# Expert weight panels loaded and released in two halves: ring loads, PE gate/up and down matmuls, and new per-slot semaphores

A Trainium2 kernel in raw Bass, reviewed for correctness before it was run.

## The reference

~~~python
import math
import jax
import jax.numpy as jnp
from jax import lax
import numpy as np
D_MODEL = 1024
BATCH = 1
SEQ = 256
DEPTH = 2
HEAD_DIM = 64
MIX_HALF = D_MODEL // 2
SGU_GROUPS = 4
SGU_WIDTH = MIX_HALF
SGU_GROUP_DIM = SGU_WIDTH // SGU_GROUPS
CHUNK = 128
DIFF_HEADS = MIX_HALF // (2 * HEAD_DIM)
DIFF_QK = DIFF_HEADS * 2 * HEAD_DIM
DIFF_V = DIFF_HEADS * 2 * HEAD_DIM
Q_BLOCK = 128
DIL_PAIRS = ((128, 1), (512, 4), (2048, 16))
DIL_GROUPS = len(DIL_PAIRS)
DIL_HEADS = MIX_HALF // HEAD_DIM
DIL_WIDTH = DIL_HEADS * HEAD_DIM
WIN_BLOCK = 128
CONV_WIDTH = MIX_HALF
CONV_K = 31
EVEN_IN = 2 * SGU_WIDTH + 2 * DIFF_QK + DIFF_V
ODD_IN = 2 * DIL_GROUPS * DIL_WIDTH + DIL_WIDTH + 2 * CONV_WIDTH
MIX_OUT = SGU_WIDTH + DIFF_V
N_EVEN = (DEPTH + 1) // 2
N_ODD = DEPTH // 2
N_EXPERTS = 16
N_EXPERT_GROUPS = 4
EXPERTS_PER_GROUP = N_EXPERTS // N_EXPERT_GROUPS
TOP_K = 2
EXPERT_FF = D_MODEL // 2
RMS_EPS = 1e-6
LN_EPS = 1e-5
kernel_name = 'hybrid_sgu_diffattn_dilated_conformer_moe'
def rms_norm(x, g):
    xf = x.astype(jnp.float32)
    y = xf * lax.rsqrt(jnp.mean(xf * xf, axis=-1, keepdims=True) + RMS_EPS)
    return (y * g.astype(jnp.float32)).astype(x.dtype)
def layer_norm(x, g, b):
    xf = x.astype(jnp.float32)
    mu = jnp.mean(xf, axis=-1, keepdims=True)
    var = jnp.mean(jnp.square(xf - mu), axis=-1, keepdims=True)
    y = (xf - mu) * lax.rsqrt(var + LN_EPS)
    return (y * g.astype(jnp.float32) + b.astype(jnp.float32)).astype(x.dtype)
def alibi_slopes(n_heads):
    return 2.0 ** (-8.0 * jnp.arange(1, n_heads + 1, dtype=jnp.float32) / n_heads)
def split_cols(x, sizes):
    outs, start = [], 0
    for s in sizes:
        outs.append(x[..., start:start + s])
        start += s
    return outs
def spatial_gating(u, v, ln_g, ln_b, w_s, b_s):
    bsz, seq, _ = v.shape
    v = layer_norm(v, ln_g, ln_b).reshape(bsz, seq // CHUNK, CHUNK, SGU_GROUPS, SGU_GROUP_DIM)
    causal = jnp.tril(jnp.ones((CHUNK, CHUNK), dtype=bool))
    w = jnp.where(causal, w_s, jnp.zeros_like(w_s))
    mixed = jnp.einsum('gts,bcsgd->bctgd', w, v) + b_s.T[None, None, :, :, None]
    return u * mixed.reshape(bsz, seq, SGU_WIDTH)
def differential_attention(q, k, v, lam, subln_g, lam_init):
    bsz, n_heads, _, seq, dh = q.shape
    n_blk = seq // Q_BLOCK
    scale = dh ** -0.5
    slopes = alibi_slopes(n_heads)
    k_pos = jnp.arange(seq)
    q_blocks = jnp.moveaxis(q.reshape(bsz, n_heads, 2, n_blk, Q_BLOCK, dh), 3, 0)
    def one_block(args):
        q_blk, blk = args
        q_pos = blk * Q_BLOCK + jnp.arange(Q_BLOCK)
        dist = q_pos[:, None] - k_pos[None, :]
        bias = -slopes[:, None, None] * dist.astype(jnp.float32)
        s = jnp.einsum('bhmqd,bhmkd->bhmqk', q_blk, k, preferred_element_type=jnp.float32)
        s = jnp.where(dist >= 0, s * scale + bias[None, :, None], -jnp.inf)
        p = jax.nn.softmax(s, axis=-1)
        a = p[:, :, 0] - lam * p[:, :, 1]
        return jnp.einsum('bhqk,bhkd->bhqd', a.astype(v.dtype), v)
    out = lax.map(one_block, (q_blocks, jnp.arange(n_blk)))
    out = jnp.moveaxis(out, 0, 2).reshape(bsz, n_heads, seq, 2 * dh)
    out = rms_norm(out, subln_g) * (1.0 - lam_init)
    return out.transpose(0, 2, 1, 3).reshape(bsz, seq, n_heads * 2 * dh)
def dilated_window_attention(q, k, v, slopes, window, dilation):
    bsz, n_heads, seq, dh = q.shape
    steps = window // dilation
    n_sub = seq // dilation
    n_blk = -(-n_sub // WIN_BLOCK)
    pad = n_blk * WIN_BLOCK - n_sub
    def to_sub(t):
        return t.reshape(bsz, n_heads, n_sub, dilation, dh).transpose(0, 1, 3, 2, 4)
    qs = jnp.pad(to_sub(q), ((0, 0), (0, 0), (0, 0), (0, pad), (0, 0)))
    kv_pad = ((0, 0), (0, 0), (0, 0), (WIN_BLOCK, pad), (0, 0))
    ks = jnp.pad(to_sub(k), kv_pad)
    vs = jnp.pad(to_sub(v), kv_pad)
    blk_shape = (bsz, n_heads, dilation, n_blk, WIN_BLOCK, dh)
    q_b = qs.reshape(blk_shape)
    def band(t):
        prev = t[:, :, :, :n_blk * WIN_BLOCK].reshape(blk_shape)
        cur = t[:, :, :, WIN_BLOCK:].reshape(blk_shape)
        return jnp.concatenate([prev, cur], axis=-2)
    k_b, v_b = band(ks), band(vs)
    i = jnp.arange(WIN_BLOCK)[:, None]
    j = jnp.arange(2 * WIN_BLOCK)[None, :]
    dist = i + WIN_BLOCK - j
    key_pos = (jnp.arange(n_blk)[:, None, None] - 1) * WIN_BLOCK + j[None]
    valid = (dist >= 0) & (dist <= steps) & (key_pos >= 0)
    bias = -slopes[:, None, None] * dist.astype(jnp.float32)
    s = jnp.einsum('bhrnqd,bhrnkd->bhrnqk', q_b, k_b, preferred_element_type=jnp.float32) * dh ** -0.5
    s = jnp.where(valid, s + bias[None, :, None, None], -jnp.inf)
    m = jnp.max(s, axis=-1, keepdims=True)
    p = jnp.exp(s - m)
    den = jnp.sum(p, axis=-1)
    o = jnp.einsum('bhrnqk,bhrnkd->bhrnqd', p.astype(v.dtype), v_b, preferred_element_type=jnp.float32)
    o = (o / den[..., None]).astype(v.dtype)
    lse = m[..., 0] + jnp.log(den)
    o = o.reshape(bsz, n_heads, dilation, n_blk * WIN_BLOCK, dh)[:, :, :, :n_sub]
    o = o.transpose(0, 1, 3, 2, 4).reshape(bsz, n_heads, seq, dh)
    lse = lse.reshape(bsz, n_heads, dilation, n_blk * WIN_BLOCK)[..., :n_sub]
    lse = lse.transpose(0, 1, 3, 2).reshape(bsz, n_heads, seq)
    return o, lse
def even_mixer(h, w_in, w_out, ln_g, ln_b, w_s, b_s, lq1, lk1, lq2, lk2, subln_g, lam_init):
    bsz, seq, _ = h.shape
    proj = h @ w_in
    u, v, q, k, vd = split_cols(proj, (SGU_WIDTH, SGU_WIDTH, DIFF_QK, DIFF_QK, DIFF_V))
    a_out = spatial_gating(jax.nn.gelu(u), jax.nn.gelu(v), ln_g, ln_b, w_s, b_s)
    q = q.reshape(bsz, seq, DIFF_HEADS, 2, HEAD_DIM).transpose(0, 2, 3, 1, 4)
    k = k.reshape(bsz, seq, DIFF_HEADS, 2, HEAD_DIM).transpose(0, 2, 3, 1, 4)
    vd = vd.reshape(bsz, seq, DIFF_HEADS, 2 * HEAD_DIM).transpose(0, 2, 1, 3)
    f32 = jnp.float32
    lam = (jnp.exp(jnp.sum(lq1.astype(f32) * lk1.astype(f32)))
           - jnp.exp(jnp.sum(lq2.astype(f32) * lk2.astype(f32))) + lam_init)
    b_out = differential_attention(q, k, vd, lam, subln_g, lam_init)
    return jnp.concatenate([a_out, b_out], axis=-1) @ w_out
def odd_mixer(h, w_in, w_out, conv_w, conv_b, conv_ln_g, conv_ln_b):
    bsz, seq, _ = h.shape
    proj = h @ w_in
    qc, kc, vc, dc = split_cols(proj, (DIL_GROUPS * DIL_WIDTH, DIL_GROUPS * DIL_WIDTH, DIL_WIDTH, 2 * CONV_WIDTH))
    def group_heads(t):
        return t.reshape(bsz, seq, DIL_GROUPS, DIL_HEADS, HEAD_DIM).transpose(2, 0, 3, 1, 4)
    qg, kg = group_heads(qc), group_heads(kc)
    v = vc.reshape(bsz, seq, DIL_HEADS, HEAD_DIM).transpose(0, 2, 1, 3)
    slopes = alibi_slopes(DIL_HEADS)
    outs, lses = [], []
    for g, (window, dilation) in enumerate(DIL_PAIRS):
        o, lse = dilated_window_attention(qg[g], kg[g], v, slopes, window, dilation)
        outs.append(o)
        lses.append(lse)
    wts = jax.nn.softmax(jnp.stack(lses), axis=0)
    c_out = jnp.sum(wts[..., None].astype(v.dtype) * jnp.stack(outs), axis=0)
    c_out = c_out.transpose(0, 2, 1, 3).reshape(bsz, seq, DIL_WIDTH)
    a, gate = split_cols(dc, (CONV_WIDTH, CONV_WIDTH))
    glu = a * jax.nn.sigmoid(gate)
    conv = lax.conv_general_dilated(glu, conv_w[:, None, :], window_strides=(1,),
                                    padding=((CONV_K - 1, 0),),
                                    dimension_numbers=('NWC', 'WIO', 'NWC'),
                                    feature_group_count=CONV_WIDTH) + conv_b
    d_out = jax.nn.silu(layer_norm(conv, conv_ln_g, conv_ln_b))
    return jnp.concatenate([c_out, d_out], axis=-1) @ w_out
def grouped_moe(h, router_w, router_b, w_gu, w_down):
    bsz, seq, dm = h.shape
    t = h.reshape(bsz * seq, dm)
    probs = jax.nn.softmax((t @ router_w).astype(jnp.float32), axis=-1)
    sel = (probs + router_b.astype(jnp.float32)).reshape(-1, N_EXPERT_GROUPS, EXPERTS_PER_GROUP)
    grp_score = jnp.sum(lax.top_k(sel, TOP_K)[0], axis=-1)
    grp = jnp.argmax(grp_score, axis=-1)
    in_grp = jnp.sum(sel * jax.nn.one_hot(grp, N_EXPERT_GROUPS, dtype=jnp.float32)[:, :, None], axis=1)
    _, local = lax.top_k(in_grp, TOP_K)
    experts = grp[:, None] * EXPERTS_PER_GROUP + local
    p_top = jnp.take_along_axis(probs, experts, axis=-1)
    gates = p_top / jnp.sum(p_top, axis=-1, keepdims=True)
    gate_dense = jnp.sum(jax.nn.one_hot(experts, N_EXPERTS, dtype=jnp.float32) * gates[..., None], axis=1)
    gu = jnp.einsum('td,edf->etf', t, w_gu)
    g, u = split_cols(gu, (EXPERT_FF, EXPERT_FF))
    act = jax.nn.silu(g) * u * gate_dense.T[:, :, None].astype(t.dtype)
    y = jnp.einsum('etf,efd->td', act, w_down)
    return y.reshape(bsz, seq, dm)
def setup_inputs(seed: int = 0) -> dict:
    key = jax.random.key(seed)
    ks = jax.random.split(key, 28)
    def nrm(k, shape, s):
        return jax.random.normal(k, shape, jnp.float32) * s
    return {
        'x': nrm(ks[0], (BATCH, SEQ, D_MODEL), 1.0),
        'c': nrm(ks[1], (BATCH, D_MODEL), 1.0),
        'norm1_g': 1.0 + nrm(ks[2], (DEPTH, D_MODEL), 0.02),
        'norm2_g': 1.0 + nrm(ks[3], (DEPTH, D_MODEL), 0.02),
        'ada_w': nrm(ks[4], (DEPTH, D_MODEL, 6 * D_MODEL), 0.5 * D_MODEL ** -0.5),
        'ada_b': nrm(ks[5], (DEPTH, 6 * D_MODEL), 0.02),
        'ev_w_in': nrm(ks[6], (N_EVEN, D_MODEL, EVEN_IN), D_MODEL ** -0.5),
        'ev_w_out': nrm(ks[7], (N_EVEN, MIX_OUT, D_MODEL), MIX_OUT ** -0.5),
        'sgu_ln_g': 1.0 + nrm(ks[8], (N_EVEN, SGU_WIDTH), 0.02),
        'sgu_ln_b': nrm(ks[9], (N_EVEN, SGU_WIDTH), 0.02),
        'sgu_w': nrm(ks[10], (N_EVEN, SGU_GROUPS, CHUNK, CHUNK), 0.5 * CHUNK ** -0.5),
        'sgu_b': 1.0 + nrm(ks[11], (N_EVEN, SGU_GROUPS, CHUNK), 0.02),
        'lam_q1': nrm(ks[12], (N_EVEN, HEAD_DIM), 0.1),
        'lam_k1': nrm(ks[13], (N_EVEN, HEAD_DIM), 0.1),
        'lam_q2': nrm(ks[14], (N_EVEN, HEAD_DIM), 0.1),
        'lam_k2': nrm(ks[15], (N_EVEN, HEAD_DIM), 0.1),
        'diff_subln_g': 1.0 + nrm(ks[16], (N_EVEN, 2 * HEAD_DIM), 0.02),
        'od_w_in': nrm(ks[17], (N_ODD, D_MODEL, ODD_IN), D_MODEL ** -0.5),
        'od_w_out': nrm(ks[18], (N_ODD, MIX_OUT, D_MODEL), MIX_OUT ** -0.5),
        'conv_w': nrm(ks[19], (N_ODD, CONV_K, CONV_WIDTH), CONV_K ** -0.5),
        'conv_b': nrm(ks[20], (N_ODD, CONV_WIDTH), 0.02),
        'conv_ln_g': 1.0 + nrm(ks[21], (N_ODD, CONV_WIDTH), 0.02),
        'conv_ln_b': nrm(ks[22], (N_ODD, CONV_WIDTH), 0.02),
        'router_w': nrm(ks[23], (D_MODEL, N_EXPERTS), D_MODEL ** -0.5),
        'router_b': nrm(ks[24], (N_EXPERTS,), 0.01),
        'moe_w_gu': nrm(ks[25], (DEPTH, N_EXPERTS, D_MODEL, 2 * EXPERT_FF), D_MODEL ** -0.5),
        'moe_w_down': nrm(ks[26], (DEPTH, N_EXPERTS, EXPERT_FF, D_MODEL), EXPERT_FF ** -0.5),
        'final_g': 1.0 + nrm(ks[27], (D_MODEL,), 0.02),
    }
def reference(x, c, norm1_g, norm2_g, ada_w, ada_b, ev_w_in, ev_w_out, sgu_ln_g, sgu_ln_b,
              sgu_w, sgu_b, lam_q1, lam_k1, lam_q2, lam_k2, diff_subln_g, od_w_in, od_w_out,
              conv_w, conv_b, conv_ln_g, conv_ln_b, router_w, router_b, moe_w_gu, moe_w_down,
              final_g):
    bsz = x.shape[0]
    c_act = jax.nn.silu(c)
    for l in range(DEPTH):
        mod = (c_act @ ada_w[l] + ada_b[l]).reshape(bsz, 6, 1, D_MODEL)
        sh1, sc1, g1, sh2, sc2, g2 = (mod[:, i] for i in range(6))
        h = rms_norm(x, norm1_g[l]) * (1.0 + sc1) + sh1
        i = l // 2
        if l % 2 == 0:
            lam_init = 0.8 - 0.6 * math.exp(-0.3 * l)
            y = even_mixer(h, ev_w_in[i], ev_w_out[i], sgu_ln_g[i], sgu_ln_b[i], sgu_w[i], sgu_b[i],
                           lam_q1[i], lam_k1[i], lam_q2[i], lam_k2[i], diff_subln_g[i], lam_init)
        else:
            y = odd_mixer(h, od_w_in[i], od_w_out[i], conv_w[i], conv_b[i], conv_ln_g[i], conv_ln_b[i])
        x = x + g1 * y
        h = rms_norm(x, norm2_g[l]) * (1.0 + sc2) + sh2
        x = x + g2 * grouped_moe(h, router_w, router_b, moe_w_gu[l], moe_w_down[l])
    return rms_norm(x, final_g)
_drawn_inputs = setup_inputs
def setup_inputs(seed=0):
    import zlib
    import numpy as np
    out = dict(_drawn_inputs(seed))
    spreads = {}
    factors = {'norm1_g': 2.772,
     'sgu_ln_g': 28.604,
     'sgu_ln_b': 26.981,
     'sgu_b': 3.974,
     'lam_q2': 28.348,
     'diff_subln_g': 15.342,
     'conv_b': 11.891,
     'conv_ln_g': 38.944,
     'conv_ln_b': 72.084,
     'final_g': 29.616,
     'norm2_g': 3.149}
    for name, (base, spread) in spreads.items():
        noise = np.random.default_rng([zlib.crc32(name.encode()), seed]).standard_normal(out[name].shape)
        drawn = base * np.exp(spread * noise) if base else spread * noise
        out[name] = jnp.asarray(drawn.astype(out[name].dtype))
    for name, factor in factors.items():
        out[name] = (out[name] * factor).astype(out[name].dtype)
    return out
~~~

## The kernel before

This version passed the check below.

Parts that the change does not touch are left out, as marked.

~~~python
from contextlib import ExitStack
import concourse.bass as bass
from concourse import mybir
ALU = mybir.AluOpType
ACT = mybir.ActivationFunctionType
AX = mybir.AxisListType.X
F32 = mybir.dt.float32
F32R = mybir.dt.float32r
I32 = mybir.dt.int32
P = 128
D = 1024
KC = D // P
T = 2
PANELS = 7
POS = 16
SLOTS = 64
W = 512
BIG = 1e34
RMS_EPS, LN_EPS = 1e-6, 1e-5
LAM_INIT = 0.2
TAPS = 31
C_C, C_NG, C_ADAB, C_CONVB, C_CLG, C_CLB = 0, 8, 40, 136, 140, 144
C_CONVW = 148
C_SGUB = C_CONVW + 4 * TAPS
C_RW = C_SGUB + 4
C_ALL = C_RW + KC * 16
R_LNG, R_LNB, R_SUBG, R_LAM, R_RB = 0, 512, 1024, 1152, 1408
R_ALL = R_RB
EV_ORDER = [("v", 512), ("q", 1024), ("k", 1536), ("vd", 2048), ("u", 0)]
OD_ORDER = [("gate", 4096), ("a", 3584), ("v", 3072), ("q1", 512), ("k1", 2048), ("q2", 1024), ("k2", 2560),
            ("q0", 0), ("k0", 1536)]
QK_BUFFER = {"1": 0, "2": 1, "0": 0}
DENSE = 10
NATURAL = 3
SORTED = POS - NATURAL
BLOCK = [(0,), (1,), (2,), (3, 4), (5,), (5,), (6, 7)] + [(k,) for k in range(8, 14)] + [(14, 15)]
FIRST, SECOND = 4, 5
RANKS = [0, 1, 12, 2, 3, 6, 7, 8, 9, 10, 11, 4, 5]
SMALL = 6
BLOCKS = len(BLOCK)
RESIDUAL_AT = 6
# ... lines 42 to 54 left out
ROUTE_ROWS = [(0, 0), (0, 1), (0, 2), (0, 3), (1, 10), (1, 11)]
GROUPS = [(0, 2), (2, 6), (6, 10), (10, 14)]
FIRST_ROWS = [(0, 0, 2), (0, 1, 3)]
ROWS_AT = {0: [(1, 0, 2), (1, 1, 3)], 1: [(1, 2, 2), (1, 3, 3)]}
ROWS_AT.update({2 + n: [(2, n, 3)] for n in range(4)})
ROWS_AT.update({6 + n: [(3, n, 3)] for n in range(4)})
SLOTS_AT = {1: 2, 4: 3}
# ... lines 62 to 84 left out
Y_USES, T_USES = y_uses(), t_uses()
def y_at(l, *use):
    return l * len(Y_USES) + Y_USES.index(use) + 1
def h_at(l, *use):
    rows = [u for u in Y_USES if u[0] == "H"]
    return l * len(rows) + rows.index(use) + 1
def t_at(l, *use):
    return l * len(T_USES) + T_USES.index(use) + 1
FIRST_ADA = [0, 2, 1, 3]
PRE = [[("ada", 0), ("ada", 2), ("in", "v"), ("in", "q"), ("ada", 1), ("ada", 3), ("ada", 4), ("ada", 5), ("in", "k"),
# ... lines 95 to 99 left out
BODY = [body_items(True), body_items(False)]
PRE_AT = [0, len(PRE[0]) + len(BODY[0])]
BODY_AT = [PRE_AT[0] + len(PRE[0]), PRE_AT[1] + len(PRE[1])]
class Place:
    def __init__(self, at):
        self.slot = at % PANELS
        self.before = at // PANELS
        self.landed = 16 * (self.before + 1)
        self.done = self.before + 1
def pre_place(l, item):
    return Place(PRE_AT[l] + PRE[l].index(item))
FRONT_AT = [5, 5]
FRONT_FREE = [11, 23]
MERGED_AT = 3
FRONT_OF = {0: 0, 1: 1, 3: 1}
def body_place(l, item):
    return Place(BODY_AT[l] + BODY[l].index(item))
class Turn:
    def __init__(self):
        self.n = 0
    def value(self, k=0):
        return self.n + k
    def tick(self):
        self.n += 1
NORM_ROOT = [1, 6, 7, 9, 10]
ATT_PE = ["S0 F T0 S2 T1 A0 A1 F T2 S4 T3 A2 A3 F T4 T5 A4 A5 F".split(),
          "S0 F T0 S2 T1 A0 A1 F T2 S4 T3 A2 A3 F T4 T5 A4 A5 F".split()]
ATT_ACT = ["S0 S1 F T0 T1 S2 S3 F T2 T3 S4 S5 F T4 F T5 F".split(),
           "S0 S1 F T0 T1 S2 S3 T2 T3 S4 S5 F T4 T5".split()]
QUARTERS = [[0, 1, 2, 3], [0, 2, 1, 3]]
def att_fill(l, j):
    nh, nk, t = (4, P, 0) if j < 2 else (2, 2 * P, 1)
    if l == 0:
# ... lines 133 to 138 left out
def trunk(nc, x, cols, rows, router_b, ada_w, ev_w_in, ev_w_out, sgu_w, od_w_in, od_w_out, w_gu, w_down,
          final_g, out):
    ctx = ExitStack()
    with ctx:
        def sb(name, shape, dt=F32):
            return ctx.enter_context(nc.sbuf_tensor(name, shape, dt))
        def sem(name):
            return ctx.enter_context(nc.semaphore(name))
        ring = sb("ring", [P, PANELS, KC * W])
        xs = sb("xs", [P, T, D])
        xh = sb("xh", [P, T, D])
        with nc.sbuf_tensor("hT_r", [P, KC * T * P], F32R) as hT_r:
# ... lines 151 to 161 left out
        HEAD, TAIL = 7168, 5632
        with nc.sbuf_tensor("scr_r", [P, HEAD], F32R) as scr_r:
# ... lines 164 to 170 left out
        with nc.sbuf_tensor("tail", [P, TAIL], F32) as tail:
            pass
        bank = [ctx.enter_context(nc.psum_tensor(f"bank{b}", [P, 512], F32)) for b in range(8)]
# ... lines 174 to 252 left out
        ROW_BANK = [bank[b] for b in (4, 5, 7, 4, 4, 5)]
# ... lines 254 to 272 left out
        hg = [view(2048 + 2048 * k, 8, 4 * SLOTS) for k in range(2)]
        actT = [view(6144 + 256 * k, 2, P) for k in range(2)]
        front = [[view(o, KC * P) for o in (1024, 4096, 5120, 6144)],
                 [xh[:, 0, :], xh[:, 1, :], gb[:, 0, :], view(3072, KC * P)]]
# ... lines 277 to 284 left out
        rg = view(0, 6, 16, base=table)
        rgs = view(96, 5, 17, base=table)
        room = view(181, 16, base=table)
        rover = view(197, 2, 16, base=table)
        target = view(229, SORTED, base=table)
        router_pick = view(272, 16, base=table)
        router_sum = view(0, 2 * P)
        key, fuller = view(243, SORTED, base=table), view(257, SORTED, base=table)
        below, chosen = view(1536, SORTED, SORTED, base=hT_all), view(1732, SORTED, SORTED, base=hT_all)
        picked = view(0, 5, SORTED, SORTED, base=hT_all)
        fgrow = gb[:, 0, :]
        front_done, half_in = sem("front_done"), sem("half_in")
        front_in = [sem("front_in0"), sem("front_in1")]
        panel_in = [sem(f"panel_in{s}") for s in range(PANELS)]
        panel_done = [sem(f"panel_done{s}") for s in range(PANELS)]
        x_in, cols_in, rows_in, rb_in, fg_in, sguw_in = (sem(n) for n in (
            "x_in", "cols_in", "rows_in", "rb_in", "fg_in", "sguw_in"))
        out_sem = sem("out_stored")
        const_step, consts, dist_i, dist_done, sguw_masked = (sem(n) for n in (
            "const_step", "consts", "dist_i", "dist_done", "sguw_masked"))
        cact_ready = sem("cact_ready")
        modp_full, modp_out = sem("modp_full"), sem("modp_out")
        acc_out, row_sum, rows_added = (sem(n) for n in ("acc_out", "row_sum", "rows_added"))
        late_out = sem("late_out")
        router_part, router_out, pick_step = (sem(n) for n in ("router_part", "router_out", "pick_step"))
        quarter, xh_dve = sem("quarter"), sem("xh_dve")
        part_ready, acc_ready, half_ready = (sem(n) for n in ("part_ready", "acc_ready", "half_ready"))
        ada_step = sem("ada_step")
        dve_step = sem("dve_step")
        x_ready, ssq_ready, pow_done, xh_ready, xT_ready = (sem(n) for n in (
            "x_ready", "ssq_ready", "pow_done", "xh_ready", "xT_ready"))
# ... lines 316 to 350 left out
        out_v = [w[0].rearrange("(c p) m -> p c m", p=P) for w in (ev_w_out, od_w_out)]
        gu_v = [w_gu[l].rearrange("e (h p c) m -> h e p (c m)", h=2, p=P) for l in range(2)]
        dn_v = [w_down[l].rearrange("e (h p c) m -> e p h (c m)", h=2, p=P) for l in range(2)]
        def rows4(s):
            return ring[:, s, :].rearrange("p (c m) -> p c m", c=4)
        def rows2(s):
            return ring[:, s, :].rearrange("p (h m) -> p h m", h=2)
        def built(l, j):
            return (BLOCKS // 2) * l + j + 1
        def mapped(l, g):
            return len(GROUPS) * l + g + 1
        def split(l, b):
            return (BLOCKS - 1) * l + b + 1
        def nth(l, b):
            return BLOCKS * l + b + 1
        FILLS = [[("in", n, h) for n, _ in EV_ORDER for h in range(2)] + [("out", j, t) for j in range(2) for t in range(2)],
                 [("in", n, h) for n, _ in OD_ORDER for h in range(2)] + [("out", j, t) for j in range(2) for t in range(2)]]
        DVE_EMPTIES = [{0, 1}, {"a", 0, 1}]
        def emptied(l, f):
            mine = FILLS[l][f][1] in DVE_EMPTIES[l]
            n = sum((FILLS[l][g][1] in DVE_EMPTIES[l]) == mine for g in range(f + 1))
            return (fill_dve if mine else fill_act)[l], n
        def wait_fill(eng, l, f):
            pl = pre_place(l, FILLS[l][f][:2])
            eng.wait_ge(panel_done[pl.slot], pl.done)
        def fill_bank(f, l=1):
            return bank[f % 4] if l else bank[4 + f] if f < 2 else bank[(f - 2) % 4]
        block = ctx.enter_context(nc.Block())
        @block.sync
        def _(sp):
            def load(pl, dst, src, wait):
                if wait:
                    sp.wait_ge(panel_done[pl.slot], pl.before)
                sp.dma_start(dst, src).then_inc(panel_in[pl.slot], 16)
            def load_pre(l):
                offs = dict(EV_ORDER if l == 0 else OD_ORDER)
                for k, (kind, n) in enumerate(PRE[l]):
                    pl = Place(PRE_AT[l] + k)
                    if kind == "ada":
                        src = ada_v[l][n // 4, n % 4]
                    elif kind == "in":
                        src = (ev_v if l == 0 else od_v)[:, :, offs[n]:offs[n] + W]
                    else:
                        src = out_v[l][:, :, n * W:(n + 1) * W]
                    load(pl, panel(pl.slot), src, PRE_AT[l] + k >= PANELS)
                    if l == 0 and k == 4:
                        sp.dma_start(sgw, sgu_w[0].rearrange("g t s -> t g s")).then_inc(sguw_in, 16)
                    if l == 0 and k == 5:
                        sp.dma_start(row, rows.partition_broadcast(P)).then_inc(rows_in, 16)
                        sp.dma_start(rb_row[:, :], router_b.partition_broadcast(P)).then_inc(rb_in, 16)
            def load_front(l, n, expert):
                src = gu_v[l][1, expert]
                for c in range(4):
                    sp.dma_start(front[n][c], src[:, c * D:(c + 1) * D]).then_inc(front_in[n], 16)
            def load_body(l):
                e = {k: k for k in range(NATURAL)}
                for at, (kind, k) in enumerate(BODY[l]):
                    if at == FRONT_AT[l]:
                        sp.wait_ge(turn_free, FRONT_FREE[l])
                        load_front(l, 0, 0)
                    if l == 1 and at == MERGED_AT:
                        sp.wait_ge(merged, 1)
                        for r in range(4):
                            for t in range(T):
                                o = 64 * (r % 2) + 32 * t
                                sp.dma_start(og_token[r::4, t, :], og_class[o:o + 32, r // 2, :]).then_inc(og_turned, 16)
                    if (kind, k) == ("X", NATURAL):
                        sp.wait_ge(lo_ready, 4 * (l + 1))
                        sp.wait_ge(row_sum, 4 + 2 * l)
                        load_front(l, 1, 1)
                    if (kind, k) == ("D", NATURAL):
                        sp.wait_ge(front_done, 3 * l + 2)
                        load_front(l, 1, e[NATURAL])
                    pl = body_place(l, (kind, k))
                    if kind == "A":
                        load(pl, panel(pl.slot), ada_v[1][k // 4, k % 4], True)
                        continue
                    if k not in e:
                        if k == NATURAL:
                            sp.wait_ge(order_ready, l + 1)
                        e[k] = sp.value_load(order[0:1, k:k + 1], min_val=0, max_val=POS - 1)
                    if kind == "D" and k in BLOCK[-1]:
                        if k == BLOCK[-1][0]:
                            places = [body_place(l, (kind, i)) for i in BLOCK[-1]]
                            continue
                        e_last = [e[i] for i in BLOCK[-1]]
                        for pl, ee in zip(places, e_last):
                            sp.wait_ge(panel_done[pl.slot], pl.before)
                            sp.dma_start(rows2(pl.slot)[:, 0:1, :], dn_v[l][ee][:, 0:1, :]).then_inc(half_in, 16)
                        for pl, ee in zip(places, e_last):
                            sp.dma_start(rows2(pl.slot)[:, 1:2, :], dn_v[l][ee][:, 1:2, :])\
                              .then_inc(panel_in[pl.slot], 16)
                        continue
                    if kind == "D":
                        load(pl, rows2(pl.slot), dn_v[l][e[k]], True)
                    else:
                        load(pl, ring[:, pl.slot, :], gu_v[l][0 if kind == "X" else 1, e[k]], True)
            def overflow(l):
                sp.wait_ge(flag_ready, l + 1)
                over = sp.value_load(flag[0:1, l:l + 1])
                with sp.If(over > 0):
                    end = BODY_AT[l] + len(BODY[l])
                    for at in range(end - PANELS, end):
                        sp.wait_ge(panel_done[at % PANELS], at // PANELS + 1)
                    with sp.Fori(0, POS) as e:
                        sp.wait_ge(ov_pe[l], e * 20 + 1)
                        sp.dma_start(ring[:, 0, :], gu_v[l][0, e]).then_inc(ov_in[l], 16)
                        sp.dma_start(ring[:, 1, :], gu_v[l][1, e]).then_inc(ov_in[l], 16)
                        sp.dma_start(rows2(2), dn_v[l][e]).then_inc(ov_in[l], 16)
                    sp.wait_ge(ov_pe[l], 20 * POS)
            sp.dma_start(col[:, :], cols).then_inc(cols_in, 16)
            for l in range(2):
                load_pre(l)
# ... lines 464 to 466 left out
        def _(pool):
# ... lines 468 to 479 left out
            for v in range(8):
                pool.memset(nslope[:, 0, v:v + 1], -(2.0 ** (-2 * (v // 2 + 1))))
                last = pool.memset(nslope[:, 1, v:v + 1], -(2.0 ** -(v + 1)))
            last.then_inc(half_step, 1)
            for c in range(4):
                pool.wait_ge(half_step, 2 * c + 1)
# ... lines 486 to 502 left out
            def root(n):
                to, of = roots[n]
                pool.wait_ge(pow_asked, n + 1)
                pool.tensor_tensor(to, of, minus_half.to_broadcast([P, of.shape[1]]), ALU.pow).then_inc(pow_done, 1)
            root(0)
            pool.wait_ge(sguw_in, 16)
# ... lines 509 to 528 left out
        def _(pe):
# ... lines 530 to 534 left out
            def give(which, ins):
                ins.then_inc(turn_full if which is turn else misc_full, 1)
                which.tick()
            def transposes(blocks, which=None, rows_=P):
                which = which or turn
                b = bank[6] if which is turn else bank[7]
# ... lines 541 to 580 left out
            def ada_sum(acc, pl):
                take(misc)
                pe.wait_ge(panel_done[pl.slot], pl.done)
                ins = column_sums(bank[7], 0, acc, ones[:, 0:1])
                give(misc, ins)
            def column_sums(b, at, acc, one):
                for m in range(4):
                    for g in range(0, P, 32):
# ... lines 589 to 591 left out
            def row_products(b, pl):
                pe.wait_ge(panel_in[pl.slot], pl.landed)
                for c in range(KC):
                    g = 32 * (c % 4)
                    ins = pe.matmul(b[g:g + 32, :], cact[:, c:c + 1].to_broadcast([P, 32]), panel(pl.slot)[:, c, :],
                                    start=(c < 4), stop=(c >= 4), skip_group_check=True)
                ins.then_inc(panel_done[pl.slot], 1)
            def ada_row(n):
                if n:
# ... lines 601 to 631 left out
            def gate_rows(l, s, halves=(0, 1)):
                for h in halves:
# ... lines 634 to 638 left out
                    give(misc, ins)
            def fill(l, f, part=None):
                p = f // 2
                kind, name, _ = FILLS[l][f]
# ... lines 643 to 654 left out
                if f % 2 == 0:
                    pe.wait_ge(panel_in[pl.slot], pl.landed)
                first_c = 4 * half + (2 if part == 1 else 0)
                for c in range(first_c, first_c + (4 if part is None else 2)):
# ... lines 659 to 676 left out
                if f % 2 == 1 and part != 0:
                    ins.then_inc(panel_done[pl.slot], 1)
            def attention(l, g, between):
                base = DENSE * l
# ... lines 681 to 776 left out
            def out_rows(j, t):
                pl = pre_place(1, ("out", j))
                w = panel(pl.slot)
                for c in range(4):
                    ins = pe.matmul(fill_bank(18 + 2 * j + t)[:, :], mixT[:, c, t * P:(t + 1) * P], w[:, c, :],
                                    start=False, stop=(c == 3), skip_group_check=True)
                ins.then_inc(*((panel_done[pl.slot], 1) if t else (out_half, 1)))
            def even():
                base = 0
# ... lines 786 to 789 left out
                def late_sums():
# ... lines 791 to 794 left out
                    pl = pre_place(0, ("ada", 10))
                    pe.wait_ge(panel_done[pl.slot], pl.done)
                    give(misc, column_sums(bank[7], 8, acc_of(10), ones[:, 0:1]))
                def spatial():
# ... lines 799 to 840 left out
            def odd():
# ... lines 842 to 848 left out
                F = lambda f, part=None: (lambda: fill(1, f, part))
# ... lines 850 to 903 left out
            def route(l):
# ... lines 905 to 932 left out
                give(misc, ins)
                if l == 0:
                    keep_busy(1, bank[0])
                    next_row_sum(3)
                else:
                    pe.wait_ge(rows_added, 2)
                    gate_row2(1)
            def gather(b, ccs, slots, w):
                for c, cc in enumerate(ccs):
                    for t in range(T):
                        for x_part in (x_hi, x_lo):
                            ins = pe.matmul(b[:, c * w:(c + 1) * w], x_part[:, t, cc * P:(cc + 1) * P],
                                            slots[:, t, 0:w], start=(t == 0 and x_part is x_hi),
                                            stop=(t == T - 1 and x_part is x_lo))
                return ins
            def gate_up(b, h, ws, first, last):
                r, done = SLOTS // len(ws), []
                for c in range(4):
                    for m in range(2):
                        for i, w in enumerate(ws):
                            o = 64 * m + r * i
                            wm = w(c).rearrange("p (u m f) -> p u m f", u=2, m=2)[:, :, m, :]
                            ins = pe.matmul(b[o:o + r, :].rearrange("p (u f) -> p u f", u=2), h[:, c, r * i:r * i + r], wm,
                                            start=(first and c == 0), stop=(last and c == 3), skip_group_check=True)
                            if c == 3 and m == 1:
                                done.append(ins)
                return done
            def chunk_of(slot):
                return lambda c: rows4(slot)[:, c, :]
            def act_T(b, act):
                for jj in range(2):
                    ins = pe.transpose(b[:, jj * P:(jj + 1) * P], act[:, jj::2], ident[:, :])
                return ins
            def down(b, aT, ws, ccs=range(4)):
                r, done = SLOTS // len(ws), []
                for cc in ccs:
                    for m in range(2):
                        for i, w in enumerate(ws):
                            o, a = 64 * m + r * i, 64 * (cc // 2) + r * i
                            ins = pe.matmul(b[o:o + r, :], aT[:, cc % 2, a:a + r], w[:, cc, W * m:W * m + W],
                                            start=(cc == 0), stop=(cc == 3), skip_group_check=True)
                            if cc == 3 and m == 1:
                                done.append(ins)
                return done
            def slots_T(b, p, ks):
                for k in ks:
                    for t in range(T):
                        o = (2 * k + t) * P
                        ins = pe.transpose(b[:, o:o + P], p[:, t, k * P:(k + 1) * P], ident[:, :])
                return ins
            def scatter_part(p, k, y, t, m, first, last):
                r = slice(64 * m, 64 * m + 64)
                return pe.matmul(bank[4 + 2 * t + m][:, :], p[r, k, t * P:(t + 1) * P], y[r, :], start=first, stop=last,
                                 skip_group_check=True)
            def experts(l):
                def fill_y(*use):
                    if y_at(l, *use) > 1:
# ... lines 990 to 995 left out
                def rows(g, n, k):
                    if n == 0:
                        pe.wait_ge(p_built, mapped(l, g))
                    b = (fill_y if k == 2 else fill_t)("H", g, n)
                    gather(b, chunks(g, n), pcur[g % 2], width(g)).then_inc(h_full if k == 2 else t_full, 1)
                def rows_there(g, half):
                    for gg, n, k in sum(ROWS_AT.values(), FIRST_ROWS):
                        if gg == g and chunks(g, n)[0] // 4 == half:
                            pe.wait_ge(*((y_free, y_at(l, "H", g, n)) if k == 2 else (t_free, t_at(l, "H", g, n))))
                def rows_of(b):
                    for g, n, k in ROWS_AT.get(b, []):
                        rows(g, n, k)
                def up(b, half):
                    g = group_of(b)
                    in_front = b in FRONT_OF and half == 1
                    places = [body_place(l, ("XY"[half], k)) for k in BLOCK[b][1 if in_front else 0:]]
                    for pl in places:
                        pe.wait_ge(panel_in[pl.slot], pl.landed)
                    if in_front:
                        pe.wait_ge(front_in[FRONT_OF[b]], {0: 64 * (l + 1), 1: 128 * l + 64, 3: 128 * l + 128}[b])
                    if half == 0 and b >= 2:
                        pe.wait_ge(act_ready, nth(l, b - 2))
                    if b == GROUPS[g][0]:
                        rows_there(g, half)
                    o = SLOTS * (b - GROUPS[g][0])
                    done = gate_up(bank[b % 2], hg_of[g][:, 4 * half:4 * half + 4, o:o + SLOTS],
                                   ([lambda c: front[FRONT_OF[b]][c]] if in_front else [])
                                   + [chunk_of(pl.slot) for pl in places], half == 0, half == 1)
                    if b != FIRST:
                        for ins, pl in zip(done[1 if in_front else 0:], places):
                            ins.then_inc(panel_done[pl.slot], 1)
                    elif half == 1:
                        done[0].then_inc(first_done, 1)
                    if in_front:
                        done[0].then_inc(front_done, 1)
                def turn_act(b):
                    pe.wait_ge(act_ready, nth(l, b))
                    act_T(fill_t("T", b), act_t[b % 2]).then_inc(t_full, 1)
                def result(b):
                    places = [body_place(l, ("D", k)) for k in BLOCK[b]]
                    pe.wait_ge(t_free, t_at(l, "T", b))
                    to, ws, ccs = fill_y("D", b), [rows4(pl.slot) for pl in places], range(4)
                    if b == BLOCKS - 1:
                        pe.wait_ge(half_in, 32 * (l + 1))
                        down(to, actT[b % 2], ws, range(2))
                        ccs = range(2, 4)
                    for pl in places:
                        pe.wait_ge(panel_in[pl.slot], pl.landed)
                    done = down(to, actT[b % 2], ws, ccs)
                    for ins, pl in zip(done, places):
                        ins.then_inc(first_done if b == FIRST else panel_done[pl.slot], 1)
                def scatter(b):
                    if l == 0 and b == 0:
                        pe.wait_ge(rows_added, 1)
                    if b % 2 == 0:
                        pe.wait_ge(t_free, t_at(l, "PT", b // 2))
                    if b < BLOCKS - 1:
                        pe.wait_ge(y_lo_ready, split(l, b))
                        for t in range(T):
                            for y in (y_hi, y_lo):
                                for m in range(2):
                                    scatter_part(pt_one[b // 2 % 2], b % 2, y[b % 2], t, m,
                                                 b == 0 and y is y_hi, False)
                        return
# ... lines 1060 to 1096 left out
            def overflow(l, over):
                with pe.If(over > 0):
                    pe.wait_ge(ssq_ready, 2 * l + 3)
                    pe.wait_ge(tail_free, 3 * (l + 1))
                    with pe.Fori(0, POS) as e:
                        d = e * 24
                        with pe.Fori(0, 24, 6) as q:
                            at = d + q
                            pe.wait_ge(ov_dve[l], at + 2)
                            slots_T(bank[3], pg[0], range(1))
                            gather(bank[2], range(KC), pcur[0], SLOTS).then_inc(ov_pe[l], 1)
                            pe.wait_ge(ov_dve[l], at + 3)
                            pe.wait_ge(ov_in[l], e * 48 + 48)
                            gate_up(bank[0], hg[0][:, 0:4, 0:SLOTS], [chunk_of(0)], True, False)
                            gate_up(bank[0], hg[0][:, 4:8, 0:SLOTS], [chunk_of(1)], False, True)[0].then_inc(ov_pe[l], 1)
                            pe.wait_ge(ov_dve[l], at + 4)
                            act_T(bank[3], act_t[0]).then_inc(ov_pe[l], 1)
                            pe.wait_ge(ov_dve[l], at + 5)
                            down(bank[2], actT[0], [rows4(2)])[0].then_inc(ov_pe[l], 1)
                            pe.wait_ge(ov_dve[l], at + 6)
                            for t in range(T):
                                for m in range(2):
# ... lines 1119 to 1143 left out
        def _(act):
            turn = Turn()
            def turn_copy(dst, n):
                act.wait_ge(turn_full, turn.value(1))
                turn.tick()
                act.activation(dst, n, ACT.Copy).then_inc(turn_free, 1)
            def square(ph, k):
                t, j = (k % 2, k // 2) if ph % 2 else (k // 2, k % 2)
# ... lines 1152 to 1220 left out
            def even():
# ... lines 1222 to 1243 left out
                def late_row_out(j):
                    pl = pre_place(0, ("ada", j))
                    act.wait_ge(panel_done[pl.slot], pl.done)
                    act.activation(acc_of(j), bank[j // 2 % 2][:, :], ACT.Copy).then_inc(late_out, 1)
                def gelu_table():
# ... lines 1249 to 1330 left out
            def row_out(n):
                l, a = ROUTE_ROWS[n]
                pl = body_place(l, ("A", a))
                act.wait_ge(panel_done[pl.slot], pl.done)
                act.activation(acc_experts[n % 4], ROW_BANK[n][:, :], ACT.Copy).then_inc(acc_out, 1)
            def route(l):
# ... lines 1337 to 1344 left out
            def experts(l):
                def rows_in_place(g, n, k):
# ... lines 1347 to 1351 left out
                    ins.then_inc(y_free if k == 2 else t_free, 1)
                def turn_out(kind, n, dst, w):
                    act.wait_ge(t_full, t_at(l, kind, n))
                    act.activation(dst.rearrange("p a b -> p (a b)")[:, 0:w], bank[3][:, 0:w], ACT.Copy).then_inc(t_free, 1)
                def rows_of(b):
                    for g, n, k in ROWS_AT.get(b, []):
# ... lines 1358 to 1361 left out
                for b in range(BLOCKS):
# ... lines 1363 to 1371 left out
                    else:
                        if b in FRONT_OF:
                            act.wait_ge(front_done, 3 * l + list(FRONT_OF).index(b) + 1)
                        for k in BLOCK[b][1 if b in FRONT_OF else 0:]:
                            pl = body_place(l, ("Y", k))
                            act.wait_ge(panel_done[pl.slot], pl.done)
                    act.activation(sil[b % 2], bank[b % 2][:, 0:256], ACT.Silu).then_inc(sil_ready, 1)
                    if b == 0:
# ... lines 1380 to 1420 left out
        def _(dve):
# ... lines 1422 to 1431 left out
            def ada_acc(a, pl, blocks=range(KC)):
                w = panel(pl.slot)
                for c in blocks:
                    if c == 0:
                        dve.wait_ge(panel_in[pl.slot], pl.landed)
                        ins = dve.tensor_scalar(a, w[:, 0, :], cact[:, 0:1], None, ALU.mult)
                    else:
                        dve.wait_ge(ada_step, 7 * ada_n[0] + c)
                        ins = dve.scalar_tensor_tensor(out=a, in0=w[:, c, :], scalar=cact[:, c:c + 1], in1=a,
                                                       op0=ALU.mult, op1=ALU.add)
                    ins.then_inc(*((ada_step, 1) if c < KC - 1 else (panel_done[pl.slot], 1)))
                if KC - 1 in blocks:
                    ada_n[0] += 1
# ... lines 1445 to 1499 left out
            def tile_1(ph):
                dve.wait_ge(pow_done, NORM_ROOT[ph])
                for j in range(2):
                    of = bank[6 + j][:, :] if ph == 2 else xs[:, 1, j * W:(j + 1) * W]
                    dve.tensor_scalar(xh[:, 1, j * W:(j + 1) * W], of, rstd[:, 1:2], None, ALU.mult).then_inc(xh_dve, 1)
            def hT_rows(ph):
                l, s = ph // 2, ph % 2
# ... lines 1507 to 1604 left out
            def token_out(t):
# ... lines 1606 to 1609 left out
                dve.wait_ge(misc_free, misc.n)
                dve.tensor_tensor(to, to, og_token[:, t, 0:512], ALU.add).then_inc(cout_ready, 1)
            def combine(n, j):
                t, hs, nh, nk = att_fill(0, j)
# ... lines 1614 to 1640 left out
            def residual(l, f, k):
# ... lines 1642 to 1651 left out
                dve.tensor_tensor(xx, xx, tmp, ALU.add).then_inc(quarter, 1)
                dve.wait_ge(quarter, 4 * l + QUARTERS[l].index(k) + 1)
            def even():
                dve.wait_ge(rows_in, 16)
# ... lines 1656 to 1660 left out
                for t in range(T):
                    dve.wait_ge(fill_act[0], t + 1)
                    step(dve.bn_stats(stat[:, 6 * t:6 * t + 6], vg[:, t, :]))
                    step(dve.bn_aggr(mv[:, 0:2], stat[:, 6 * t:6 * t + 6]))
                    dve.tensor_scalar(mv[:, 3:4], mv[:, 1:2], LN_EPS, None, ALU.add).then_inc(pow_asked, 1)
                    dve.wait_ge(pow_done, 2 + t)
                    step(dve.tensor_scalar(vn[:, t, :], vg[:, t, :], mv[:, 0:1], mv[:, 2:3], ALU.subtract, ALU.mult))
# ... lines 1668 to 1891 left out
            def capacity(l):
# ... lines 1893 to 1898 left out
                step(dve.tensor_reduce(cmax[:, 0:1], room, AX, ALU.max))
                dve.tensor_scalar(flag[:, l:l + 1], cmax[:, 0:1], 0.0, None, ALU.is_gt).then_inc(flag_ready, 1)
            def slot_map(dst, table, g):
                for k, b in enumerate(range(*GROUPS[g])):
                    cs = columns(b)
# ... lines 1904 to 1909 left out
                ins.then_inc(p_built, 1)
            def slot_gates(dst, table, j):
                twice = slot_no.rearrange("p (a n) -> p a n", a=2)
                for k, b in enumerate((2 * j, 2 * j + 1)):
# ... lines 1914 to 1920 left out
                ins.then_inc(pg_built, 1)
            def rows_in_place(h, l, ccs, src, w):
                for c, cc in enumerate(ccs):
                    ins = dve.tensor_scalar(h[:, cc, 0:w], src[:, c * w:(c + 1) * w], xscale(l, cc), xshift(l, cc),
                                            ALU.mult, ALU.add)
                return ins
            def experts(l):
# ... lines 1928 to 1930 left out
                def result(b):
                    if b == FIRST:
                        dve.wait_ge(first_done, 2 * l + 2)
                    else:
                        for k in BLOCK[b]:
                            pl = body_place(l, ("D", k))
                            dve.wait_ge(panel_done[pl.slot], pl.done)
                    if b == BLOCKS - 1:
                        dve.tensor_tensor(ysb[b % 2], bank[2][:, :], gb[:, 1, 0:W], ALU.mult).then_inc(y_free, 1)
# ... lines 1940 to 1993 left out
            def overflow(l, over):
                with dve.If(over > 0):
                    dve.wait_ge(tail_free, 3 * (l + 1))
                    with dve.Fori(0, POS) as e:
                        p, a = e * 20, e * 4
                        for q in range(4):
# ... lines 2000 to 2017 left out
                            dve.wait_ge(ov_pe[l], p + (5 * q + 3))
                            dve.tensor_copy(actT[0].rearrange("p a b -> p (a b)"), bank[3][:, 0:256]).then_inc(ov_dve[l], 1)
                            dve.wait_ge(ov_pe[l], p + (5 * q + 4))
                            dve.tensor_tensor(ysb[0], bank[2][:, :], gb[:, 1, 0:W], ALU.mult).then_inc(ov_dve[l], 1)
# ... lines 2022 to 2028 left out
            for n in range(4):
                pl = pre_place(0, ("ada", FIRST_ADA[n]))
                dve.wait_ge(panel_done[pl.slot], pl.done)
                dve.tensor_copy(acc_even[n % 2], bank[6][:, :]).then_inc(acc_ready, 1)
                ada_out(0, FIRST_ADA[n])
# ... lines 2034 to 2071 left out
def kernel(x, c, norm1_g, norm2_g, ada_w, ada_b, ev_w_in, ev_w_out, sgu_ln_g, sgu_ln_b, sgu_w, sgu_b, lam_q1, lam_k1,
# ... lines 2073 to 2095 left out
    args = [nc.dram_tensor(n, a.shape, mybir.dt.from_np(a.dtype), kind="ExternalInput").ap() for n, a in arrays.items()]
    y = nc.dram_tensor("y_dram", (T * P, D), F32, kind="ExternalOutput").ap()
# ... lines 2098 to 2101 left out
~~~

## The change

Each expert weight panel in the seven-slot ring was loaded by one DMA (the last block's down panels by two) and released only after its last matmul. The change loads a body panel as two half-panel DMAs with separate semaphores, so the PE can start on contraction chunks 0 and 1 while chunks 2 and 3 are still in flight. The PE also signals when it has finished the lower half of a panel, so the lower half of the next panel can be fetched into that slot early. Ada panels and the last block's down panels keep their existing loading paths.

~~~diff
--- before.py
+++ after.py
@@ -113,8 +113,15 @@
 MERGED_AT = 3
 FRONT_OF = {0: 0, 1: 1, 3: 1}
 def body_place(l, item):
     return Place(BODY_AT[l] + BODY[l].index(item))
+HALVED = {BODY_AT[l] + k for l in range(2) for k, (kind, e) in enumerate(BODY[l])
+          if kind != "A" and not (kind == "D" and e in BLOCK[-1])}
+def halved_in(slot, upto):
+    return sum(1 for at in HALVED if at % PANELS == slot and at <= upto)
+def first_half(l, item):
+    at = BODY_AT[l] + BODY[l].index(item)
+    return at % PANELS, 16 * halved_in(at % PANELS, at)
 class Turn:
     def __init__(self):
         self.n = 0
     def value(self, k=0):
@@ -296,8 +303,10 @@
         front_done, half_in = sem("front_done"), sem("half_in")
         front_in = [sem("front_in0"), sem("front_in1")]
         panel_in = [sem(f"panel_in{s}") for s in range(PANELS)]
         panel_done = [sem(f"panel_done{s}") for s in range(PANELS)]
+        first_in = [sem(f"first_in{s}") for s in range(PANELS)]
+        first_done_half = [sem(f"first_done_half{s}") for s in range(PANELS)]
         x_in, cols_in, rows_in, rb_in, fg_in, sguw_in = (sem(n) for n in (
             "x_in", "cols_in", "rows_in", "rb_in", "fg_in", "sguw_in"))
         out_sem = sem("out_stored")
         const_step, consts, dist_i, dist_done, sguw_masked = (sem(n) for n in (
@@ -381,8 +390,18 @@
             def load(pl, dst, src, wait):
                 if wait:
                     sp.wait_ge(panel_done[pl.slot], pl.before)
                 sp.dma_start(dst, src).then_inc(panel_in[pl.slot], 16)
+            def load_halves(l, item, dst, src):
+                at = BODY_AT[l] + BODY[l].index(item)
+                pl = body_place(l, item)
+                if at - PANELS in HALVED:
+                    sp.wait_ge(first_done_half[pl.slot], halved_in(pl.slot, at - PANELS))
+                else:
+                    sp.wait_ge(panel_done[pl.slot], pl.before)
+                sp.dma_start(dst[:, 0:4 * W], src[:, 0:4 * W]).then_inc(first_in[pl.slot], 16)
+                sp.wait_ge(panel_done[pl.slot], pl.before)
+                sp.dma_start(dst[:, 4 * W:8 * W], src[:, 4 * W:8 * W]).then_inc(panel_in[pl.slot], 16)
             def load_pre(l):
                 offs = dict(EV_ORDER if l == 0 else OD_ORDER)
                 for k, (kind, n) in enumerate(PRE[l]):
                     pl = Place(PRE_AT[l] + k)
@@ -441,11 +460,18 @@
                             sp.dma_start(rows2(pl.slot)[:, 1:2, :], dn_v[l][ee][:, 1:2, :])\
                               .then_inc(panel_in[pl.slot], 16)
                         continue
                     if kind == "D":
-                        load(pl, rows2(pl.slot), dn_v[l][e[k]], True)
+                        at_ = BODY_AT[l] + at
+                        if at_ - PANELS in HALVED:
+                            sp.wait_ge(first_done_half[pl.slot], halved_in(pl.slot, at_ - PANELS))
+                        else:
+                            sp.wait_ge(panel_done[pl.slot], pl.before)
+                        sp.dma_start(rows2(pl.slot)[:, 0:1, :], dn_v[l][e[k]][:, 0:1, :]).then_inc(first_in[pl.slot], 16)
+                        sp.wait_ge(panel_done[pl.slot], pl.before)
+                        sp.dma_start(rows2(pl.slot)[:, 1:2, :], dn_v[l][e[k]][:, 1:2, :]).then_inc(panel_in[pl.slot], 16)
                     else:
-                        load(pl, ring[:, pl.slot, :], gu_v[l][0 if kind == "X" else 1, e[k]], True)
+                        load_halves(l, (kind, k), ring[:, pl.slot, :], gu_v[l][0 if kind == "X" else 1, e[k]])
             def overflow(l):
                 sp.wait_ge(flag_ready, l + 1)
                 over = sp.value_load(flag[0:1, l:l + 1])
                 with sp.If(over > 0):
@@ -944,17 +970,21 @@
                             ins = pe.matmul(b[:, c * w:(c + 1) * w], x_part[:, t, cc * P:(cc + 1) * P],
                                             slots[:, t, 0:w], start=(t == 0 and x_part is x_hi),
                                             stop=(t == T - 1 and x_part is x_lo))
                 return ins
-            def gate_up(b, h, ws, first, last):
+            def gate_up(b, h, ws, first, last, upper=None, lower_done=()):
                 r, done = SLOTS // len(ws), []
                 for c in range(4):
+                    if c == 2 and upper:
+                        upper()
                     for m in range(2):
                         for i, w in enumerate(ws):
                             o = 64 * m + r * i
                             wm = w(c).rearrange("p (u m f) -> p u m f", u=2, m=2)[:, :, m, :]
                             ins = pe.matmul(b[o:o + r, :].rearrange("p (u f) -> p u f", u=2), h[:, c, r * i:r * i + r], wm,
                                             start=(first and c == 0), stop=(last and c == 3), skip_group_check=True)
+                            if c == 1 and m == 1 and i >= len(ws) - len(lower_done):
+                                ins.then_inc(lower_done[i - len(ws)], 1)
                             if c == 3 and m == 1:
                                 done.append(ins)
                 return done
             def chunk_of(slot):
@@ -962,16 +992,20 @@
             def act_T(b, act):
                 for jj in range(2):
                     ins = pe.transpose(b[:, jj * P:(jj + 1) * P], act[:, jj::2], ident[:, :])
                 return ins
-            def down(b, aT, ws, ccs=range(4)):
+            def down(b, aT, ws, ccs=range(4), upper=None, lower_done=()):
                 r, done = SLOTS // len(ws), []
                 for cc in ccs:
+                    if cc == 2 and upper:
+                        upper()
                     for m in range(2):
                         for i, w in enumerate(ws):
                             o, a = 64 * m + r * i, 64 * (cc // 2) + r * i
                             ins = pe.matmul(b[o:o + r, :], aT[:, cc % 2, a:a + r], w[:, cc, W * m:W * m + W],
                                             start=(cc == 0), stop=(cc == 3), skip_group_check=True)
+                            if cc == 1 and m == 1 and lower_done:
+                                ins.then_inc(lower_done[i], 1)
                             if cc == 3 and m == 1:
                                 done.append(ins)
                 return done
             def slots_T(b, p, ks):
@@ -1008,10 +1042,14 @@
                 def up(b, half):
                     g = group_of(b)
                     in_front = b in FRONT_OF and half == 1
                     places = [body_place(l, ("XY"[half], k)) for k in BLOCK[b][1 if in_front else 0:]]
-                    for pl in places:
-                        pe.wait_ge(panel_in[pl.slot], pl.landed)
+                    for k in BLOCK[b][1 if in_front else 0:]:
+                        slot, n = first_half(l, ("XY"[half], k))
+                        pe.wait_ge(first_in[slot], n)
+                    def upper():
+                        for pl in places:
+                            pe.wait_ge(panel_in[pl.slot], pl.landed)
                     if in_front:
                         pe.wait_ge(front_in[FRONT_OF[b]], {0: 64 * (l + 1), 1: 128 * l + 64, 3: 128 * l + 128}[b])
                     if half == 0 and b >= 2:
                         pe.wait_ge(act_ready, nth(l, b - 2))
@@ -1019,9 +1057,10 @@
                         rows_there(g, half)
                     o = SLOTS * (b - GROUPS[g][0])
                     done = gate_up(bank[b % 2], hg_of[g][:, 4 * half:4 * half + 4, o:o + SLOTS],
                                    ([lambda c: front[FRONT_OF[b]][c]] if in_front else [])
-                                   + [chunk_of(pl.slot) for pl in places], half == 0, half == 1)
+                                   + [chunk_of(pl.slot) for pl in places], half == 0, half == 1, upper,
+                                   [first_done_half[pl.slot] for pl in places] if b != FIRST else ())
                     if b != FIRST:
                         for ins, pl in zip(done[1 if in_front else 0:], places):
                             ins.then_inc(panel_done[pl.slot], 1)
                     elif half == 1:
@@ -1038,11 +1077,17 @@
                     if b == BLOCKS - 1:
                         pe.wait_ge(half_in, 32 * (l + 1))
                         down(to, actT[b % 2], ws, range(2))
                         ccs = range(2, 4)
-                    for pl in places:
-                        pe.wait_ge(panel_in[pl.slot], pl.landed)
-                    done = down(to, actT[b % 2], ws, ccs)
+                    else:
+                        for k in BLOCK[b]:
+                            slot, n = first_half(l, ("D", k))
+                            pe.wait_ge(first_in[slot], n)
+                    def upper():
+                        for pl in places:
+                            pe.wait_ge(panel_in[pl.slot], pl.landed)
+                    done = down(to, actT[b % 2], ws, ccs, upper,
+                                [first_done_half[pl.slot] for pl in places] if b not in (FIRST, BLOCKS - 1) else ())
                     for ins, pl in zip(done, places):
                         ins.then_inc(first_done if b == FIRST else panel_done[pl.slot], 1)
                 def scatter(b):
                     if l == 0 and b == 0:
~~~

## The check

The check is the build for the chip, then a run in the instruction-level simulator with its race detector on. The run must end, and the outputs must be finite and agree with the reference within bounds. The ways it can end:

A. it passes
B. a data race: two accesses to the same memory (SBUF, PSUM or DRAM) that nothing orders, a PSUM bank conflict among them
C. a semaphore race: a wait that different increments can meet, or an increment or clear that is not ordered with a wait and can change what the wait sees
D. deadlock or hang: instructions wait on each other for ever, whether the build finds the cycle, the simulator stops, or the run times out
E. NaN or inf turns up in an output or on the way
F. wrong values: finite, but they differ from the reference by more than the check allows
G. a read of memory that was never written or still holds another tile's data, or an access out of bounds
H. the build refuses the kernel: no space, an operand or instruction that the hardware rules do not allow, or a check of the builder such as low-precision accumulation
I. the chip stops the program with an error

## The review, before the run

**Half boundaries.** A slot holds `KC * W` = 4096 floats, and `rows4` views it as 4 chunks of 1024.
- `dst[:, 0:4 * W]` covers 2048 floats, exactly chunks 0 and 1.
- For down panels, `rows2(...)[:, 0:1, :]` is the same 2048 floats, and `dn_v` orders its source as (h, c, m), so half 0 is `cc` 0 and 1.
- `upper()` runs at `c == 2` or `cc == 2`, before any read of the second half. No matmul reads bytes its wait does not cover.

**`first_in`.** Every item in `HALVED` adds 16 once on its slot. `first_half` waits for `16 * halved_in(slot, at)`, counted over both layers.
- The next first-half load on a slot waits for `first_done_half`, which the PE raises after its own `first_in` wait. If the previous occupant was not halved, the load waits for full `panel_done`.
- A wait therefore cannot be met by a later DMA's increments.

**`panel_in`.** Exactly one 16 per occupant remains, now from the second half, so `pl.landed` still holds. That DMA still follows `sp.wait_ge(panel_done[pl.slot], pl.before)`.

**`first_done_half`.** There must be one increment per halved item.
- One weight: `i = 0`, and index `i - len(ws)` = -1 is the only entry.
- Two weights, blocks (6, 7) and (14, 15): indices -2 and -1.
- Block 3, half 1: `ws` is the front buffer plus expert 4, and `lower_done` has one entry. Only `i = 1` signals.
- Blocks 0 and 1, half 1: `places` is empty, so nothing signals or waits.
- Expert 5 serves blocks 4 and 5. Block 4 passes `()` and block 5 signals, after both blocks have read the panel. `result` excludes `FIRST` in the same way.
- D of 14 and 15 is outside `HALVED`, and `result` passes no `lower_done` for the last block. Their successors wait on `panel_done`.

**Overwrite of a lower half in use.** The signal sits on the matmul with `c == 1 and m == 1` for that weight. Matmuls complete in program order (the Trainium skill, "TensorE: Matmul & The Clock Gate"), so all reads of chunks 0 and 1 are finished. Only the PE reads X, Y and D panels. Body ada panels are followed by the full `panel_done` wait.

**Ordering lost by starting earlier.** `up` for blocks 0 and 1 has no `act_ready` wait, so their banks could have relied on what `panel_in` implied.
- The first seven body items follow PRE occupants, which are not in `HALVED`. Their first half still waits on the same `panel_done`.
- Where the weaker wait applies, the replaced `panel_done` was raised by the PE itself. No ordering with ACT or DVE disappears.
- SP's waits on `turn_free`, `lo_ready`, `row_sum`, `order_ready` and `front_done` still precede the first half in SP order.

**Deadlock.** Each new SP wait is met no later than the `panel_done` wait it precedes, and SP's item order is unchanged. A two-expert block needs X7's first half after X6's second half, but both depend only on previous occupants. The last block's second `down` starts at `cc == 2`, so `upper()` is called.

**Other callers.** Overflow calls use the defaults, and SP waits for the last seven `panel_done` values before reusing slots 0 to 2.

**Build.** No matmul takes two increments: the lower signal is at chunk 1 and the panel signal at chunk 3. Fourteen semaphores are added against the 256 on the core, of which some are reserved. The listing hides part of the declarations, but the visible ones number around fifty. Dynamic half slices already existed in the last block's down loads, and dynamic quarter slices in `load_front`.

**Numerics.** Matmul order, start and stop flags and operands are unchanged. Only waits sit between chunks.

The least trusted place is the shared panel of blocks 4 and 5 together with the negative indexing of `lower_done`. The counts close there. What remains is code not shown: a hidden ring reader or a resource limit.

A 0.89, B 0.03, C 0.02, D 0.03, E 0.003, F 0.01, G 0.005, H 0.01, I 0.002.

Forecast: A.

## The result

The version passed the check. It also gave the right result on a Trainium2 chip.

## Why

No earlier try and no run with a part left out is shown. What follows rests on the code and on the pass.

**Landing of the lower half.** The first half has its own semaphore: `sp.dma_start(dst[:, 0:4 * W], src[:, 0:4 * W]).then_inc(first_in[pl.slot], 16)`. The PE waits for `16 * halved_in(slot, at)` before chunks 0 and 1. `upper()` waits on `panel_in` at `c == 2` or `cc == 2`, before the upper 2048 floats are read. Had both halves raised one semaphore, 16 could have been made up of parts of both transfers. The Trainium skill, "DMA: Bandwidth & Descriptors", describes that trap for two DMAs in flight on one semaphore. Here the second half gives `panel_in` its single 16 per occupant, so the count in `pl.landed` is still right, though for a halved panel it now comes from the upper half alone.

**Early refill of the lower half.** In code order the PE signals at `if c == 1 and m == 1`, and it signals `panel_done` after chunk 3. SP writes the lower half after the first signal and the upper half after the second. The matmul carrying the first signal is the last to read chunk 1 of that weight. A signal at `c == 0` would have let SP overwrite chunk 1 before it was read (not run).

**Slots that change kind.** `halved_in` counts only `HALVED` items, so ada panels and the last block's down panels do not move it. The branch `if at - PANELS in HALVED` matters for that reason. After an unhalved occupant, a wait on the latest `first_done_half` count could already be met, and SP could overwrite a panel not yet read. The `else` waits for the whole `panel_done`. Using `pl.before` as the count would instead have asked for more increments than the halved items give, and SP would have hung (neither was run).

**One panel used by two blocks.** `BLOCK` holds `(5,)` twice, so blocks 4 and 5 read the same expert panels. `if b != FIRST else ()` and `if b not in (FIRST, BLOCKS - 1) else ()` silence block 4, and block 5 gives the one signal. If both had signalled, the count would have been one too high. SP could then have replaced chunks 0 and 1 before block 5 read them (not run).

**Front buffer beside a ring panel.** In block 3, half 1, `ws` has two entries and `lower_done` one. The test `i >= len(ws) - len(lower_done)` gives `i >= 1`, and the index `i - len(ws)` is -1. In `down`, the two lists have the same length whenever `lower_done` is not empty, so `lower_done[i]` is right there.

**Ordering through the weaker wait.** The shorter wait replaces a `panel_done` that the PE itself raised for an X, Y or D panel. Starting earlier therefore drops no ordering with ScalarE or VectorE. Where the previous occupant was unhalved, the full wait remains.

**Progress.** SP keeps its item order. Each `first_done_half` signal comes before the `panel_done` signal of the same panel in PE order, so no new cycle appears. The matmul order and the start and stop flags do not change, so neither do the sums.

The evidence does not settle whether the overflow branch ran, nor whether the change made the kernel faster. The contents of `body_items` are not printed, so the per-slot sequence cannot be written out item by item.

## On a chip

On a chip two half-panel transfers in flight may land in an order the simulator did not try; the Trainium skill, "DMA: Bandwidth & Descriptors", says that only the full increment of 16 shows a transfer has landed. Here each half has its own semaphore and its own full wait in the code. The version also gave the right result on a Trainium2 chip, though no count of chip runs is shown.

## The review in hindsight

The forecast was right. Two steps decided it. The first was the count of one `first_done_half` increment per halved item, with "Block 4 passes `()` and block 5 signals, after both blocks have read the panel". The second was asking which ordering an earlier start removes, and answering that "the replaced `panel_done` was raised by the PE itself".

There is one small gap. The indexing was worked out only in the form used by `gate_up`, with negative indices. `down` uses `lower_done[i]`, which would be wrong if its list were shorter than `ws`. It is safe because `result` builds `ws` and the signal list from the same `places`. The list of two-weight cases also leaves out block 3, half 0, and the down step of experts 3 and 4, where both entries signal and the counts still close.

## What to carry to other kernels

When one buffer load is split into two transfers so that the first half can be read before the second has landed, give each half its own semaphore, and wait for its full count before the first read of that half. When a buffer is released in parts, count one release signal per occupant, look for occupants that two steps share, and check what the wait becomes when the previous occupant was not split. Then ask which engine raised the signal that the shorter wait replaces, since another engine may have relied on it.
